# Expert weight loads split along the contraction instead of the columns, and expert token indices issued a pair ahead

A Trainium2 kernel in raw Bass, reviewed for correctness before it was run.

## The reference

~~~python
import math
import jax
import jax.numpy as jnp
from jax import lax
import numpy as np
D_MODEL = 2048
BATCH = 1
SEQ = 256
DEPTH = 1
DEC_BATCH = 8
DEC_SEQ = 16
PAST_LEN = 512
CHUNK = 64
CONV_WIDTH = 4
RMS_EPS = 1e-6
SSM_INNER = D_MODEL
SSM_HEAD_DIM = 64
SSM_HEADS = SSM_INNER // SSM_HEAD_DIM
SSM_GROUPS = 4
SSM_HEADS_PER_GROUP = SSM_HEADS // SSM_GROUPS
SSM_STATE = 128
SSM_CONV_DIM = SSM_INNER + 2 * SSM_GROUPS * SSM_STATE
LRU_WIDTH = D_MODEL
LRU_BLOCKS = 16
LRU_BLOCK_WIDTH = LRU_WIDTH // LRU_BLOCKS
LRU_C = 8.0
N_EXPERT_GROUPS = 4
EXPERTS_PER_GROUP = 8
N_EXPERTS = N_EXPERT_GROUPS * EXPERTS_PER_GROUP
TOP_K = 2
EXPERT_FF = D_MODEL // 4
MOE_BLOCK = 256
PLE_DIM = 256
OFF_Z = SSM_INNER
OFF_XBC = OFF_Z + SSM_CONV_DIM
OFF_DT = OFF_XBC + SSM_HEADS
OFF_GY = OFF_DT + LRU_WIDTH
OFF_XL = OFF_GY + LRU_WIDTH
OFF_GM = OFF_XL + D_MODEL
IN_DIM = OFF_GM + D_MODEL
kernel_name = 'hybrid_ssd_rglru_hiermoe_stream_step'
def _rms_norm(x, g):
    x32 = x.astype(jnp.float32)
    y = x32 * lax.rsqrt(jnp.mean(x32 * x32, axis=-1, keepdims=True) + RMS_EPS)
    return (y * g.astype(jnp.float32)).astype(x.dtype)
def _causal_conv(x, buf, w, bias):
    xp = jnp.concatenate([buf.astype(x.dtype), x], axis=1)
    y = lax.conv_general_dilated(xp, w[:, None, :].astype(x.dtype), window_strides=(1,), padding='VALID',
                                 dimension_numbers=('NWC', 'WIO', 'NWC'), feature_group_count=x.shape[-1])
    return y + bias.astype(x.dtype), xp[:, -(CONV_WIDTH - 1):]
def _ssd(x, dt, a_neg, bm, cm, h0):
    f32 = jnp.float32
    b, L = x.shape[:2]
    G, HG, P, N = SSM_GROUPS, SSM_HEADS_PER_GROUP, SSM_HEAD_DIM, SSM_STATE
    pad = (-L) % CHUNK
    c = (L + pad) // CHUNK
    def chunked(t):
        t = jnp.pad(t.astype(f32), [(0, 0), (0, pad)] + [(0, 0)] * (t.ndim - 2))
        return t.reshape((b, c, CHUNK) + t.shape[2:])
    xc = chunked(x).reshape(b, c, CHUNK, G, HG, P)
    dtc = chunked(dt).reshape(b, c, CHUNK, G, HG)
    bc = chunked(bm)
    cc = chunked(cm)
    a_cum = jnp.cumsum(dtc * a_neg.astype(f32).reshape(G, HG), axis=2)
    causal = jnp.tril(jnp.ones((CHUNK, CHUNK), dtype=bool))[None, None, :, :, None, None]
    seg = a_cum[:, :, :, None] - a_cum[:, :, None, :]
    decay_in = jnp.exp(jnp.where(causal, seg, -jnp.inf))
    xdt = xc * dtc[..., None]
    cb = jnp.einsum('bclgn,bcsgn->bclsg', cc, bc)
    y_diag = jnp.einsum('bclsg,bclsgh,bcsghp->bclghp', cb, decay_in, xdt)
    decay_out = jnp.exp(a_cum[:, :, -1:] - a_cum)
    chunk_states = jnp.einsum('bcsgn,bcsgh,bcsghp->bcghpn', bc, decay_out, xdt)
    chunk_decay = jnp.exp(a_cum[:, :, -1])
    def step(h, inp):
        dec, st = inp
        return dec[..., None, None] * h + st, h
    h_last, h_prev = lax.scan(step, h0.astype(f32).reshape(b, G, HG, P, N),
                              (jnp.moveaxis(chunk_decay, 1, 0), jnp.moveaxis(chunk_states, 1, 0)))
    h_prev = jnp.moveaxis(h_prev, 0, 1)
    y_off = jnp.einsum('bclgn,bcghpn,bclgh->bclghp', cc, h_prev, jnp.exp(a_cum))
    y = (y_diag + y_off).reshape(b, c * CHUNK, SSM_HEADS, P)[:, :L]
    return y, h_last.reshape(b, SSM_HEADS, P, N)
def _rg_lru(x, h0, w_a, b_a, w_x, b_x, lam):
    f32 = jnp.float32
    b, L, _ = x.shape
    x32 = x.astype(f32)
    xb = x32.reshape(b, L, LRU_BLOCKS, LRU_BLOCK_WIDTH)
    r = jax.nn.sigmoid(jnp.einsum('blnk,nkj->blnj', xb, w_a.astype(f32)).reshape(b, L, LRU_WIDTH) + b_a.astype(f32))
    i = jax.nn.sigmoid(jnp.einsum('blnk,nkj->blnj', xb, w_x.astype(f32)).reshape(b, L, LRU_WIDTH) + b_x.astype(f32))
    log_a = -LRU_C * r * jax.nn.softplus(-lam.astype(f32))
    a = jnp.exp(log_a)
    u = jnp.sqrt(-jnp.expm1(2.0 * log_a)) * (i * x32)
    u = u.at[:, 0].add(a[:, 0] * h0.astype(f32))
    def combine(left, right):
        a_l, u_l = left
        a_r, u_r = right
        return a_l * a_r, a_r * u_l + u_r
    _, h = lax.associative_scan(combine, (a, u), axis=1)
    return h, h[:, -1]
def _hier_moe(x2, w_rg, b_rg, w_re, b_re, w_gate, w_up, w_down):
    f32 = jnp.float32
    T = x2.shape[0]
    x32 = x2.astype(f32)
    g_prob = jax.nn.softmax(x32 @ w_rg.astype(f32) + b_rg.astype(f32), axis=-1)
    g_w, g_idx = lax.top_k(g_prob, 1)
    e_logit = (x32 @ w_re.astype(f32) + b_re.astype(f32)).reshape(T, N_EXPERT_GROUPS, EXPERTS_PER_GROUP)
    e_logit = jnp.take_along_axis(e_logit, g_idx[:, :, None], axis=1)[:, 0]
    e_w, e_local = lax.top_k(jax.nn.softmax(e_logit, axis=-1), TOP_K)
    e_w = e_w / jnp.sum(e_w, axis=-1, keepdims=True)
    weight = (g_w * e_w).reshape(-1)
    expert = (g_idx * EXPERTS_PER_GROUP + e_local).reshape(-1).astype(jnp.int32)
    n_assign = T * TOP_K
    blk = max(8, min(MOE_BLOCK, n_assign // N_EXPERTS))
    n_blocks = -(-n_assign // blk) + N_EXPERTS
    order = jnp.argsort(expert)
    sorted_e = expert[order]
    token = (order // TOP_K).astype(jnp.int32)
    counts = jnp.bincount(expert, length=N_EXPERTS)
    padded = (counts + blk - 1) // blk * blk
    pad_end = jnp.cumsum(padded)
    pad_start = pad_end - padded
    seg_start = jnp.cumsum(counts) - counts
    dest = pad_start[sorted_e] + jnp.arange(n_assign) - seg_start[sorted_e]
    row_token = jnp.zeros((n_blocks * blk,), jnp.int32).at[dest].set(token)
    block_expert = jnp.minimum(jnp.searchsorted(pad_end, jnp.arange(n_blocks) * blk, side='right'), N_EXPERTS - 1)
    def expert_block(args):
        rows, e = args
        xb = x2[rows]
        hdn = jax.nn.silu(xb @ w_gate[e]) * (xb @ w_up[e])
        return hdn @ w_down[e]
    ys = lax.map(expert_block, (row_token.reshape(n_blocks, blk), block_expert)).reshape(n_blocks * blk, -1)
    contrib = ys[dest] * weight[order][:, None].astype(ys.dtype)
    return jnp.zeros_like(x2).at[token].add(contrib)
def _layer(x, p, ssm0, sconv0, lru0, lconv0, lp):
    f32 = jnp.float32
    b, L, _ = x.shape
    xn = _rms_norm(x, lp['g_mix'])
    proj = xn @ lp['w_in']
    z, xbc, dt_raw, gate_y, x_lru, gate_m, gate_r = jnp.split(proj, [OFF_Z, OFF_XBC, OFF_DT, OFF_GY, OFF_XL, OFF_GM], axis=-1)
    xbc, sconv_new = _causal_conv(xbc, sconv0, lp['conv_m_w'], lp['conv_m_b'])
    xbc = jax.nn.silu(xbc)
    xs, bm, cm = jnp.split(xbc, [SSM_INNER, SSM_INNER + SSM_GROUPS * SSM_STATE], axis=-1)
    xs = xs.reshape(b, L, SSM_HEADS, SSM_HEAD_DIM)
    dt = jax.nn.softplus(dt_raw.astype(f32) + lp['dt_bias'].astype(f32))
    y_ssm, ssm_new = _ssd(xs, dt, -jnp.exp(lp['a_log'].astype(f32)),
                          bm.reshape(b, L, SSM_GROUPS, SSM_STATE), cm.reshape(b, L, SSM_GROUPS, SSM_STATE), ssm0)
    y_ssm = y_ssm + lp['d_skip'].astype(f32)[:, None] * xs.astype(f32)
    y_ssm = _rms_norm(y_ssm.reshape(b, L, SSM_INNER) * jax.nn.silu(z.astype(f32)), lp['g_ssm']).astype(x.dtype)
    o_m = y_ssm @ lp['w_out_m']
    xl, lconv_new = _causal_conv(x_lru, lconv0, lp['conv_r_w'], lp['conv_r_b'])
    h, lru_new = _rg_lru(xl, lru0, lp['w_lru_a'], lp['b_lru_a'], lp['w_lru_x'], lp['b_lru_x'], lp['lru_lambda'])
    o_r = (h.astype(x.dtype) * jax.nn.gelu(gate_y)) @ lp['w_out_r']
    mixed = jax.nn.sigmoid(gate_m) * o_m + jax.nn.sigmoid(gate_r) * o_r
    x = x + mixed @ lp['w_o']
    xn2 = _rms_norm(x, lp['g_ffn'])
    x = x + _hier_moe(xn2.reshape(b * L, D_MODEL), lp['w_router_group'], lp['b_router_group'],
                      lp['w_router_expert'], lp['b_router_expert'], lp['w_exp_gate'], lp['w_exp_up'],
                      lp['w_exp_down']).reshape(b, L, D_MODEL)
    ple_gate = jax.nn.sigmoid(_rms_norm(x, lp['g_ple']) @ lp['w_ple_gate'])
    x = x + ple_gate * (p.astype(x.dtype) @ lp['w_ple'])
    return x, ssm_new, sconv_new, lru_new, lconv_new
def setup_inputs(seed: int = 0) -> dict:
    key = jax.random.key(seed)
    ks = iter(jax.random.split(key, 64))
    def nrm(shape, scale):
        return jax.random.normal(next(ks), shape, jnp.float32) * scale
    def gain(shape):
        return 1.0 + nrm(shape, 0.02)
    dt0 = jnp.exp(jax.random.uniform(next(ks), (DEPTH, SSM_HEADS), jnp.float32, math.log(1e-3), math.log(1e-1)))
    a0 = jax.random.uniform(next(ks), (DEPTH, LRU_WIDTH), jnp.float32, 0.9, 0.999)
    return {
        'x_prompt': nrm((BATCH, SEQ, D_MODEL), 1.0),
        'x_sample': nrm((DEC_BATCH, DEC_SEQ, D_MODEL), 1.0),
        'state_ssm': nrm((DEPTH, DEC_BATCH, SSM_HEADS, SSM_HEAD_DIM, SSM_STATE), 0.5),
        'state_ssm_conv': nrm((DEPTH, DEC_BATCH, CONV_WIDTH - 1, SSM_CONV_DIM), 1.0),
        'state_lru': nrm((DEPTH, DEC_BATCH, LRU_WIDTH), 0.5),
        'state_lru_conv': nrm((DEPTH, DEC_BATCH, CONV_WIDTH - 1, LRU_WIDTH), 1.0),
        'p_prompt': nrm((DEPTH, BATCH, SEQ, PLE_DIM), 1.0),
        'p_sample': nrm((DEPTH, DEC_BATCH, DEC_SEQ, PLE_DIM), 1.0),
        'g_mix': gain((DEPTH, D_MODEL)),
        'w_in': nrm((DEPTH, D_MODEL, IN_DIM), D_MODEL ** -0.5),
        'conv_m_w': nrm((DEPTH, CONV_WIDTH, SSM_CONV_DIM), 0.5),
        'conv_m_b': nrm((DEPTH, SSM_CONV_DIM), 0.01),
        'dt_bias': dt0 + jnp.log(-jnp.expm1(-dt0)),
        'a_log': jnp.log(jax.random.uniform(next(ks), (DEPTH, SSM_HEADS), jnp.float32, 1.0, 16.0)),
        'd_skip': gain((DEPTH, SSM_HEADS)),
        'g_ssm': gain((DEPTH, SSM_INNER)),
        'w_out_m': nrm((DEPTH, SSM_INNER, D_MODEL), SSM_INNER ** -0.5),
        'conv_r_w': nrm((DEPTH, CONV_WIDTH, LRU_WIDTH), 0.5),
        'conv_r_b': nrm((DEPTH, LRU_WIDTH), 0.01),
        'w_lru_a': nrm((DEPTH, LRU_BLOCKS, LRU_BLOCK_WIDTH, LRU_BLOCK_WIDTH), LRU_BLOCK_WIDTH ** -0.5),
        'b_lru_a': nrm((DEPTH, LRU_WIDTH), 0.01),
        'w_lru_x': nrm((DEPTH, LRU_BLOCKS, LRU_BLOCK_WIDTH, LRU_BLOCK_WIDTH), LRU_BLOCK_WIDTH ** -0.5),
        'b_lru_x': nrm((DEPTH, LRU_WIDTH), 0.01),
        'lru_lambda': jnp.log(a0) - jnp.log1p(-a0),
        'w_out_r': nrm((DEPTH, LRU_WIDTH, D_MODEL), LRU_WIDTH ** -0.5),
        'w_o': nrm((DEPTH, D_MODEL, D_MODEL), D_MODEL ** -0.5),
        'g_ffn': gain((DEPTH, D_MODEL)),
        'w_router_group': nrm((DEPTH, D_MODEL, N_EXPERT_GROUPS), D_MODEL ** -0.5),
        'b_router_group': nrm((DEPTH, N_EXPERT_GROUPS), 0.01),
        'w_router_expert': nrm((DEPTH, D_MODEL, N_EXPERTS), D_MODEL ** -0.5),
        'b_router_expert': nrm((DEPTH, N_EXPERTS), 0.01),
        'w_exp_gate': nrm((DEPTH, N_EXPERTS, D_MODEL, EXPERT_FF), D_MODEL ** -0.5),
        'w_exp_up': nrm((DEPTH, N_EXPERTS, D_MODEL, EXPERT_FF), D_MODEL ** -0.5),
        'w_exp_down': nrm((DEPTH, N_EXPERTS, EXPERT_FF, D_MODEL), EXPERT_FF ** -0.5),
        'g_ple': gain((DEPTH, D_MODEL)),
        'w_ple_gate': nrm((DEPTH, D_MODEL, D_MODEL), D_MODEL ** -0.5),
        'w_ple': nrm((DEPTH, PLE_DIM, D_MODEL), PLE_DIM ** -0.5),
        'g_final': gain((D_MODEL,)),
    }
def reference(x_prompt, x_sample, state_ssm, state_ssm_conv, state_lru, state_lru_conv, p_prompt, p_sample,
              g_mix, w_in, conv_m_w, conv_m_b, dt_bias, a_log, d_skip, g_ssm, w_out_m,
              conv_r_w, conv_r_b, w_lru_a, b_lru_a, w_lru_x, b_lru_x, lru_lambda, w_out_r, w_o,
              g_ffn, w_router_group, b_router_group, w_router_expert, b_router_expert,
              w_exp_gate, w_exp_up, w_exp_down, g_ple, w_ple_gate, w_ple, g_final):
    bp = x_prompt.shape[0]
    hp = x_prompt
    hs = x_sample
    ssm_p, sconv_p, lru_p, lconv_p = [], [], [], []
    ssm_s, sconv_s, lru_s, lconv_s = [], [], [], []
    for i in range(DEPTH):
        lp = {
            'g_mix': g_mix[i], 'w_in': w_in[i], 'conv_m_w': conv_m_w[i], 'conv_m_b': conv_m_b[i],
            'dt_bias': dt_bias[i], 'a_log': a_log[i], 'd_skip': d_skip[i], 'g_ssm': g_ssm[i],
            'w_out_m': w_out_m[i], 'conv_r_w': conv_r_w[i], 'conv_r_b': conv_r_b[i],
            'w_lru_a': w_lru_a[i], 'b_lru_a': b_lru_a[i], 'w_lru_x': w_lru_x[i], 'b_lru_x': b_lru_x[i],
            'lru_lambda': lru_lambda[i], 'w_out_r': w_out_r[i], 'w_o': w_o[i], 'g_ffn': g_ffn[i],
            'w_router_group': w_router_group[i], 'b_router_group': b_router_group[i],
            'w_router_expert': w_router_expert[i], 'b_router_expert': b_router_expert[i],
            'w_exp_gate': w_exp_gate[i], 'w_exp_up': w_exp_up[i], 'w_exp_down': w_exp_down[i],
            'g_ple': g_ple[i], 'w_ple_gate': w_ple_gate[i], 'w_ple': w_ple[i],
        }
        zero_ssm = jnp.zeros((bp, SSM_HEADS, SSM_HEAD_DIM, SSM_STATE), jnp.float32)
        zero_sconv = jnp.zeros((bp, CONV_WIDTH - 1, SSM_CONV_DIM), x_prompt.dtype)
        zero_lru = jnp.zeros((bp, LRU_WIDTH), jnp.float32)
        zero_lconv = jnp.zeros((bp, CONV_WIDTH - 1, LRU_WIDTH), x_prompt.dtype)
        hp, a1, a2, a3, a4 = _layer(hp, p_prompt[i], zero_ssm, zero_sconv, zero_lru, zero_lconv, lp)
        ssm_p.append(a1)
        sconv_p.append(a2)
        lru_p.append(a3)
        lconv_p.append(a4)
        hs, b1, b2, b3, b4 = _layer(hs, p_sample[i], state_ssm[i], state_ssm_conv[i], state_lru[i], state_lru_conv[i], lp)
        ssm_s.append(b1)
        sconv_s.append(b2)
        lru_s.append(b3)
        lconv_s.append(b4)
    y_prompt = _rms_norm(hp, g_final)
    y_sample = _rms_norm(hs, g_final)
    return (y_prompt, y_sample,
            jnp.stack(ssm_p), jnp.stack(sconv_p), jnp.stack(lru_p), jnp.stack(lconv_p),
            jnp.stack(ssm_s), jnp.stack(sconv_s), jnp.stack(lru_s), jnp.stack(lconv_s))
_drawn_inputs = setup_inputs
def setup_inputs(seed=0):
    import zlib
    import numpy as np
    out = dict(_drawn_inputs(seed))
    spreads = {}
    factors = {'conv_m_b': 3.534,
     'd_skip': 11.897,
     'b_lru_a': 24.334,
     'b_lru_x': 8.0,
     'b_router_group': 35.755,
     'b_router_expert': 4.625,
     'g_ple': 42.863,
     'g_final': 8.101}
    for name, (base, spread) in spreads.items():
        noise = np.random.default_rng([zlib.crc32(name.encode()), seed]).standard_normal(out[name].shape)
        drawn = base * np.exp(spread * noise) if base else spread * noise
        out[name] = jnp.asarray(drawn.astype(out[name].dtype))
    for name, factor in factors.items():
        out[name] = (out[name] * factor).astype(out[name].dtype)
    return out
~~~

## The kernel before

This version passed the check below.

Parts that the change does not touch are left out, as marked.

~~~python
import concourse.bass as bass
from concourse import mybir
from contextlib import ExitStack
PARAM_DMAS, CONSTS = 13, 14
SSD_LINKS, LRU_LINKS = 50, 24
D = 2048
KC = D // 128
SEQ, NSEQ, SLEN = 256, 8, 16
T = SEQ + NSEQ * SLEN
NT = T // 128
HEADS, HP, NST, GROUPS = 32, 64, 128, 4
HPG = HEADS // GROUPS
XBC = D + 2 * GROUPS * NST
TAPS = 4
HIST = TAPS - 1
PADDED = HIST + SEQ + NSEQ * (HIST + SLEN)
CONV = PADDED - HIST
S0 = SEQ + HIST
SPAD = SLEN + HIST
OFF_Z, OFF_X = 0, D
OFF_B, OFF_C = OFF_X + D, OFF_X + D + GROUPS * NST
OFF_DT = OFF_X + XBC
OFF_GY = OFF_DT + HEADS
OFF_XL = OFF_GY + D
OFF_GM = OFF_XL + D
OFF_GR = OFF_GM + D
EG, EPG = 4, 8
NE = EG * EPG
FF = D // 4
FC = FF // 128
SLOTS = 64
PASSES = T // SLOTS
PAIRS = NE // 2
PLE = 256
EPS = 1e-6
SLAB = 256
SLABF = KC * SLAB
BIG = 1.0e30
P_GMIX, P_GFFN, P_GPLE, P_GSSM = 0, 16, 32, 48
P_BA, P_BX, P_LAM, P_CB = 64, 80, 96, 112
P_CW = 152
P_CR = P_CW + TAPS * 24
P_ROWS = P_CR + TAPS * 16
NCONV = 40
C_DT, C_CUM, C_DD, C_DDF = 0, 3, 6, 9
def hybrid_stream_step(nc, a, outs, scr):
    fp32, i32, fp16 = mybir.dt.float32, mybir.dt.int32, mybir.dt.float16
    ALU, ACT, AX = mybir.AluOpType, mybir.ActivationFunctionType, mybir.AxisListType
# ... lines 49 to 52 left out
    with ctx:
        arena = ctx.enter_context(nc.sbuf_tensor("arena", [128, 53200], fp32))
        banks = [ctx.enter_context(nc.psum_tensor(f"bank{i}", [128, 512], fp32)) for i in range(8)]
        def sem(name):
            return ctx.enter_context(nc.semaphore(name))
# ... lines 58 to 66 left out
        RING, RA, RY, RH, RT = 0, 6 * SLABF, 6 * SLABF + 6144, 6 * SLABF + 2 * 6144, 6 * SLABF + 3 * 6144
# ... lines 68 to 71 left out
        Y = v3(arena[:, RY:RY + 6144], KC)
        H = v3(arena[:, RH:RH + 6144], KC)
# ... lines 74 to 109 left out
        BT, CT = rh.take(T), rh.take(T)
# ... lines 111 to 163 left out
        L = v3(rr.take(NT * 36), NT)
# ... lines 165 to 214 left out
        def cols(w, at):
            return w[0, :, ds(at, SLAB)].rearrange("(k p) c -> p k c", p=128)
        class Chain:
            def __init__(self, eng, s):
# ... lines 219 to 237 left out
        def pstreams(ap):
            return ap[:, S0:PADDED].rearrange("p (b t) -> p b t", t=SPAD)
        lru_rows = slot[5][:, 1536:1664]
        tail_rows = arena[0:27, 4 * SLABF:4 * SLABF + NCONV * 128]
        ss_c, ms_c, rt_c, rstd_c = 128, 140, 152, 164
# ... lines 243 to 246 left out
        def _(sp):
            for t in range(NT):
                src = a["x_prompt"][0, t * 128:(t + 1) * 128, :] if t < 2 else a["x_sample"].rearrange("b s d -> (b s) d")
                sp.dma_start(x_in[:, t, :], src).then_inc(x_loaded, 16)
            sp.dma_start(w_dt, w_in[0, :, OFF_DT:OFF_DT + HEADS].rearrange("(k p) c -> p k c", p=128)).then_inc(dt_loaded, 16)
            def load_slab(parity, w, at, used, count):
                sp.wait_ge(used, count)
                sp.sem_inc(wait_stop, 1)
                sp.dma_start(slab[parity], cols(w, at)).then_inc(slab_loaded[parity], 16)
            with sp.Fori(0, GROUPS) as g:
                sp.wait_ge(dt_done, 1)
                sp.wait_ge(proj_done, 10 * g + 1)
                for n, off in enumerate((OFF_B, OFF_C)):
                    sp.dma_start(slab[2][:, :, n * 128:(n + 1) * 128],
                                 w_in[0, :, ds(g * NST + off, NST)].rearrange("(k p) c -> p k c", p=128)).then_inc(side_loaded, 16)
                load_slab(0, w_in, g * 512 + OFF_X, proj_done, 10 * g + 1)
                load_slab(1, w_in, g * 512 + OFF_X + SLAB, proj_done, 10 * g + 2)
                sp.wait_ge(cum_stored, 16)
                sp.wait_ge(dt_tr, 1)
                sp.wait_ge(y_done, 4 * g + 1)
                sp.wait_ge(y_mm, 4 * g + 1)
                sp.dma_start(decay, acum_d[ds(g * HPG, HPG), :].partition_broadcast(128)).then_inc(cum_loaded, 16)
                for half in range(2):
                    sp.dma_start(growth[half * 64:(half + 1) * 64, :, :],
                                 acum_d[ds(g * HPG, HPG), :].rearrange("(j h) t -> h j t", h=2)[half].partition_broadcast(64)
                                 ).then_inc(cum_loaded, 16)
                load_slab(0, w_in, g * 512 + OFF_Z, proj_done, 10 * g + 6)
                load_slab(1, w_in, g * 512 + OFF_Z + SLAB, proj_done, 10 * g + 8)
            with sp.Fori(0, GROUPS) as g:
                sp.wait_ge(proj_done, 34)
                sp.wait_ge(l_mm, 4 * g + 1)
                for n, name in enumerate(("w_lru_a", "w_lru_x")):
                    sp.dma_start(lw[:, 4 * n:4 * n + 4, :], a[name][0, ds(g * 4, 4), :, :].rearrange("n k j -> k n j")).then_inc(side_loaded, 16)
                load_slab(0, w_in, g * 512 + OFF_XL, proj_done, 8 * g + 40)
                load_slab(1, w_in, g * 512 + OFF_XL + SLAB, proj_done, 8 * g + 42)
                load_slab(0, w_in, g * 512 + OFF_GY, proj_done, 8 * g + 44)
                load_slab(1, w_in, g * 512 + OFF_GY + SLAB, proj_done, 8 * g + 46)
            sp.wait_ge(proj_done, 74)
            with sp.Fori(0, 8) as i:
                load_slab(0, w_in, i * SLAB + OFF_GM, mix_mm, 8 * i + 1)
                load_slab(1, a["w_out_m"], i * SLAB, mix_mm, 8 * i + 2)
                load_slab(0, w_in, i * SLAB + OFF_GR, mix_mm, 8 * i + 4)
                load_slab(1, a["w_out_r"], i * SLAB, mix_mm, 8 * i + 6)
            sp.wait_ge(mix_mm, 66)
            with sp.Fori(0, 4) as i:
                load_slab(0, a["w_o"], i * 512, wo_mm, 6 * i + 1)
                load_slab(1, a["w_o"], i * 512 + SLAB, wo_mm, 6 * i + 3)
            sp.wait_ge(pass_ready, 1)
            n_pass = sp.value_load(npass_i[0:1, 0:1], min_val=1, max_val=PASSES)
            sp.wait_ge(mix_done, KC + 2)
            sp.wait_ge(wo_mm, 27)
            sp.wait_ge(n_tr, 24)
            sp.wait_ge(xn_stored, NT * 16)
            sp.wait_ge(tails_stored, 96)
            with sp.Fori(0, n_pass) as p:
                sp.wait_ge(comb_done, p * (2 * NT) + 1)
                sp.sem_inc(wait_stop, 1)
                with sp.Fori(0, NE) as e:
                    for s in range(6):
                        sp.wait_ge(e_step, (p * NE + e) * 8 + (1, 2, 3, 4, 6, 8)[s])
                        if s < 4:
                            w = a["w_exp_gate" if s < 2 else "w_exp_up"]
                            src = w[0, ds(e, 1), :, (s % 2) * SLAB:(s % 2 + 1) * SLAB].rearrange("o (k p) c -> p (o k) c", p=128)
                            dst = slab[s]
                        else:
                            src = a["w_exp_down"][0, ds(e, 1), :, (s - 4) * 1024:(s - 3) * 1024].rearrange("o (k p) c -> p (o k) c", p=128)
                            dst = v3(slot[s], FC)
                        sp.dma_start(dst, src).then_inc(ew_loaded[s], 16)
            sp.wait_ge(e_step, n_pass * (8 * NE) + 8)
            sp.dma_start(w_ple_sb, a["w_ple"][0].rearrange("(k p) c -> p k c", p=128)).then_inc(ple_in, 16)
            sp.dma_start(gfin, a["g_final"].partition_broadcast(128)).then_inc(gfin_in, 16)
            sp.wait_ge(comb_done, n_pass * (2 * NT) + 1)
            sp.sem_inc(wait_stop, 1)
            with sp.Fori(0, 4) as i:
                for s in range(2):
                    sp.wait_ge(ple_mm, 6 * i + 3 * s + 1)
                    sp.dma_start(slab[s], cols(a["w_ple_gate"], i * 512 + s * SLAB)).then_inc(pslab[s], 16)
        @block.gpsimd
        def _(pool):
            n = 0
            def rows(src, at, count):
                done = 0
                while done < count:
                    r = at + done
                    m = min(count - done, 128 - r % 128)
                    pool.dma_start(prow[r % 128:r % 128 + m, r // 128, :], src[done:done + m, :]).then_inc(params_in, 16)
                    done += m
                    nonlocal n
                    n += 1
            r16 = lambda ap: ap.rearrange("o (c p) -> (o c) p", p=128)
            pool.memset(slot[5][:, 0:384], 0.0).then_inc(consts_ready, 1)
            pool.wait_ge(consts_ready, 1)
            for name, at in (("g_mix", P_GMIX), ("g_ffn", P_GFFN), ("g_ple", P_GPLE), ("g_ssm", P_GSSM),
                             ("b_lru_a", P_BA), ("b_lru_x", P_BX), ("lru_lambda", P_LAM)):
                rows(r16(a[name]), at, 16)
            rows(r16(a["conv_m_b"]), P_CB, 24)
            rows(r16(a["conv_r_b"]), P_CB + 24, 16)
            rows(a["conv_m_w"].rearrange("o k (c p) -> (o k c) p", p=128), P_CW, 96)
            rows(a["conv_r_w"].rearrange("o k (c p) -> (o k c) p", p=128), P_CR, 64)
            assert n == PARAM_DMAS, n
# ... lines 347 to 366 left out
            pool.memset(rmask[:, SEQ:T].rearrange("p (c t) -> p c t", t=SLEN)[:, :, 0:1], 0.0).then_inc(consts_ready, 1)
            pool.iota(iota64, pattern=[[1, 64]], base=0, channel_multiplier=0, allow_small_or_imprecise_dtypes=True).then_inc(consts_ready, 1)
            assert CONSTS == 14
            pool.dma_start(hist_rows[:, 0:XBC], a["state_ssm_conv"][0].rearrange("b k c -> (b k) c")).then_inc(setup_in, 16)
# ... lines 371 to 373 left out
            pool.dma_start(dcol[:, 1:2], a["a_log"].rearrange("o h -> h o")).then_inc(setup_in, 16)
            for half in range(2):
                pool.dma_start(dskip[half * 64:(half + 1) * 64, :],
                               a["d_skip"][0].rearrange("(c h) -> h c", h=2)[half].partition_broadcast(64),
                               allow_slow_non_contiguous=True).then_inc(setup_in, 16)
            pool.wait_ge(dt_step, 3)
            pool.dma_start(acum_d, cumT).then_inc(cum_stored, 16)
# ... lines 381 to 399 left out
            for t in range(NT):
                src = a["x_prompt"][0, t * 128:(t + 1) * 128, :] if t < 2 else a["x_sample"].rearrange("b s d -> (b s) d")
                pool.dma_start(x_res[:, t, :], src).then_inc(x_again, 16)
            pool.dma_start(w_r[:, :, 0:EG], a["w_router_group"][0].rearrange("(k p) c -> p k c", p=128)).then_inc(router_in, 16)
            pool.dma_start(w_r[:, :, EG:36], a["w_router_expert"][0].rearrange("(k p) c -> p k c", p=128)).then_inc(router_in, 16)
            pool.dma_start(rbias[:, 0:EG], a["b_router_group"][0].partition_broadcast(128)).then_inc(router_in, 16)
            pool.dma_start(rbias[:, EG:36], a["b_router_expert"][0].partition_broadcast(128)).then_inc(router_in, 16)
            pool.iota(ie32, pattern=[[1, NE]], base=0, channel_multiplier=0, allow_small_or_imprecise_dtypes=True).then_inc(consts_ready, 1)
            pool.iota(ir32, pattern=[[-1, NE]], base=100, channel_multiplier=0, allow_small_or_imprecise_dtypes=True).then_inc(consts_ready, 1)
            pool.iota(tokid, pattern=[[128, NT]], base=0, channel_multiplier=1, allow_small_or_imprecise_dtypes=True).then_inc(consts_ready, 1)
            for t in range(NT):
                pool.wait_ge(n_scaled, NT + t + 1)
# ... lines 412 to 431 left out
            for t in range(NT):
                src = a["p_prompt"][0, 0, t * 128:(t + 1) * 128, :] if t < 2 else a["p_sample"][0].rearrange("b s d -> (b s) d")
                pool.dma_start(p_in[:, t, :], src).then_inc(p_loaded, 16)
        @block.scalar
        def _(act):
            A = nc.scalar.activation
# ... lines 438 to 442 left out
            act.sem_inc(l_sig, 2)
            def square_tile(n, src):
                if n >= 2:
                    act.wait_ge(n_tr, 4 * (n - 1))
                if n >= 5:
                    act.wait_ge(xn_stored, 16 * min(n - 4, NT))
                A(nrm[n % 2], src, ACT.Square, accum_out=sm[:, ss_c + n:ss_c + n + 1]).then_inc(n_sq, 1)
                act.wait_ge(n_ms, n + 1)
                A(sm[:, rt_c + n:rt_c + n + 1], sm[:, ms_c + n:ms_c + n + 1], ACT.Sqrt).then_inc(n_rt, 1)
# ... lines 452 to 546 left out
            with act.Fori(0, 8) as i:
                for src, dst in ((0, sg_m), (2, sg_r)):
                    for cc in range(2):
                        act.wait_ge(mix_mm, 8 * i + 2 * src + cc + 3)
                        act.wait_ge(mix_done, 2 * i + cc + 1)
                        A(dst[cc], banks[2 * src + cc][:, 0:T], ACT.Sigmoid).then_inc(mix_sig, 1)
            act.wait_ge(tails_stored, 96)
            for t in range(NT):
# ... lines 555 to 562 left out
            with act.Fori(0, n_pass) as p:
                act.wait_ge(comb_done, p * (2 * NT) + 1)
                with act.Fori(0, PAIRS) as q:
                    for x in range(2):
                        E = p * NE + 2 * q + x
                        act.wait_ge(e_step, 8 * E + 8 + 2)
                        act.wait_ge(gu_done, E + 1)
                        A(hsil[x], v3(banks[2 * x][:, 0:256], FC), ACT.Silu).then_inc(gu_act, 1)
                        for b in range(4):
                            act.wait_ge(e_step, 8 * E + 8 + 5 + b)
                            if b % 2 == 0:
                                act.wait_ge(yrow_out[b // 2], 16 * E + 1)
                            A(yrow[0:SLOTS, b // 2, (b % 2) * 512:(b % 2) * 512 + 512], banks[6 + b % 2][0:SLOTS, :], ACT.Copy).then_inc(dn_free, 1)
                            if b % 2 == 1:
                                act.wait_ge(dn_free, 4 * E + b + 3)
                                act.dma_start(y_d[ds((2 * q + x) * SLOTS, SLOTS), (b // 2) * 1024:(b // 2 + 1) * 1024],
                                              yrow[0:SLOTS, b // 2, :]).then_inc(yrow_out[b // 2], 16)
            for t in range(NT):
                act.wait_ge(comb_done, n_pass * (2 * NT) + 1)
# ... lines 582 to 585 left out
            with act.Fori(0, 4) as i:
                for n in range(6):
                    act.wait_ge(ple_mm, 6 * i + n + 4)
                    act.wait_ge(ple_done, 6 * i + n + 5)
                    A(gsig[n % 2], banks[n][:, 0:SLAB], ACT.Sigmoid).then_inc(ple_sig, 1)
            for t in range(NT):
                act.wait_ge(ple_done, 24 + 6)
# ... lines 593 to 600 left out
                dst = y_p[0, t * 128:(t + 1) * 128, :] if t < 2 else y_s.rearrange("b s d -> (b s) d")
                act.dma_start(dst, yfin[t % 2]).then_inc(f_out[t % 2], 16)
            act.wait_ge(f_out[0], 32)
            act.wait_ge(f_out[1], 16)
# ... lines 605 to 608 left out
        def _(dve):
            V = nc.vector
            link = Chain(dve, dch)
            TT, TS, STT = V.tensor_tensor, V.tensor_scalar, V.scalar_tensor_tensor
# ... lines 613 to 620 left out
            V.memset(ss_acc, 0.0)
            def norm_tile(n, src, gain, dst, t):
                dve.wait_ge(n_sq, n + 1)
                TS(sm[:, ms_c + n:ms_c + n + 1], sm[:, ss_c + n:ss_c + n + 1], 1.0 / D, EPS, ALU.mult, ALU.add).then_inc(n_ms, 1)
                dve.wait_ge(n_rt, n + 1)
                rstd = sm[:, rstd_c + n:rstd_c + n + 1]
                link(V.reciprocal(rstd, sm[:, rt_c + n:rt_c + n + 1]))
                TS(nrm[n % 2], src, rstd, None, ALU.mult).then_inc(n_scaled, 1)
                for b in range(4):
                    dve.wait_ge(n_tr, 4 * n + b + 1)
# ... lines 631 to 791 left out
            with dve.Fori(0, 4) as i:
                for n in range(6):
                    dve.wait_ge(wo_mm, 6 * i + n + 4)
                    xr = x_res[:, n % 3, ds(i * 512 + (n // 3) * SLAB, SLAB)]
                    TT(xr, xr, banks[n][:, 0:SLAB], ALU.add).then_inc(wo_done, 1)
            dve.wait_ge(wo_done, 24 + 6)
            for t in range(NT):
# ... lines 799 to 802 left out
            R = lambda c: rcol[:, c, :]
# ... lines 804 to 840 left out
            link(V.tensor_reduce(rrow[:, 0:1], banks[6][:, 0:NE], AX.X, ALU.max))
            link(TS(rrow[:, 8:8 + PASSES], iota64[:, 0:PASSES], float(SLOTS), None, ALU.mult))
            link(TT(rrow[:, 8:8 + PASSES], rrow[:, 0:1].broadcast_to([128, PASSES]), rrow[:, 8:8 + PASSES], ALU.is_gt))
            link(V.tensor_reduce(rrow[:, 1:2], rrow[:, 8:8 + PASSES], AX.X, ALU.add))
            for k, oh in enumerate((oh1, oh2)):
                link(TT(c1, oh, spread_mid(ie32, NT), ALU.mult))
                link(V.tensor_reduce(R(12 + 2 * k), c1, AX.X, ALU.add))
                link(TT(c1, oh, rankm, ALU.mult))
                link(V.tensor_reduce(R(13 + 2 * k), c1, AX.X, ALU.add))
                link(TS(R(12 + 2 * k), R(12 + 2 * k), float(SLOTS), None, ALU.mult))
            link(STT(rankm, Msel, 1000.0, rankm, ALU.mult, ALU.add))
            link(TS(rankm, rankm, 1000.0, None, ALU.subtract))
            link(V.memset(idx_all, 0))
            V.tensor_copy(npass_i[:, 0:1], rrow[:, 1:2]).then_inc(pass_ready, 1)
            dve.wait_ge(pass_ready, 1)
            n_pass = dve.value_load(npass_i[0:1, 0:1], min_val=1, max_val=PASSES)
            dve.sem_inc(xe_evac, 2)
            mlink = Chain(dve, mch)
            with dve.Fori(0, n_pass) as p:
                mlink.loop(p, 14)
                for t in range(NT):
                    last = TT(pick[:, t, :].rearrange("p (e s) -> p e s", s=SLOTS), spread(rankm[:, t, :], SLOTS),
                              spread_mid(iota64, NE), ALU.is_equal)
                last.then_inc(pick_ready, 1)
                dve.wait_ge(pick_ready, p + 1)
                mlink(TS(rankm, rankm, float(SLOTS), None, ALU.subtract))
                for k in range(2):
                    expert, rank = R(12 + 2 * k), R(13 + 2 * k)
                    mlink(TS(R(17), rank, float(SLOTS), None, ALU.is_lt))
                    mlink(STT(R(17), rank, 0.0, R(17), ALU.is_ge, ALU.mult))
                    mlink(TT(R(18), expert, rank, ALU.add))
                    mlink(TT(R(18), R(18), R(17), ALU.mult))
                    V.tensor_copy(ridx[:, k * NT:(k + 1) * NT], R(18))
                    mlink(TT(pweight[:, k, :], eweight[:, k, :], R(17), ALU.mult))
                    mlink(TS(rank, rank, float(SLOTS), None, ALU.subtract))
                dve.wait_ge(idx_mm, p * PAIRS + PAIRS)
                mlink(V.tensor_copy(idx_all[:, 0:PAIRS], banks[0][:, 0:PAIRS]))
                def next_tokens(n, q):
                    V.tensor_copy(idx_cur, idx_all[:, ds(q, 1)] if not isinstance(q, int) else idx_all[:, q:q + 1]).then_inc(idx_ready, 1)
                    for b in range(4):
                        dve.wait_ge(xe_tr, n * 4 + b + 2)
                        TT(xe[:, 4 * b:4 * b + 4, :], v3(banks[4 + b % 2][:, :], 4),
                           spread(pcol[:, P_GFFN + 4 * b:P_GFFN + 4 * b + 4], 128), ALU.mult).then_inc(xe_evac, 1)
                next_tokens(p * (PAIRS + 1), 0)
                with dve.Fori(0, PAIRS) as q:
                    for x in range(2):
                        E = p * NE + 2 * q + x
                        dve.wait_ge(e_step, 8 * E + 8 + 4)
                        dve.wait_ge(gu_act, E + 2)
                        dve.wait_ge(e_step, 8 * E + 8)
                        TT(hid[x], hsil[x], v3(banks[2 * x + 1][:, 0:256], FC), ALU.mult).then_inc(gu_done, 1)
                    next_tokens(p * (PAIRS + 1) + q + 1, q + 1)
                for n in range(2 * NT):
                    k, t = n % 2, n // 2
                    dve.wait_ge(comb_in[n % 2], p * (16 * NT) + 16 * (n // 2 + 1))
                    STT(x_res[:, t, :], cg[n % 2], pweight[:, k, t:t + 1], x_res[:, t, :], ALU.mult, ALU.add).then_inc(comb_done, 1)
                    dve.wait_ge(comb_done, p * (2 * NT) + n + 2)
                mlink.end(1, 14)
            for t in range(NT):
                norm_tile(2 * NT + t, x_res[:, t, :], P_GPLE, xn2T, t)
            with dve.Fori(0, 4) as i:
                for n in range(6):
                    dve.wait_ge(ple_sig, 6 * i + n + 1)
                    xr = x_res[:, n % 3, ds(i * 512 + (n // 3) * SLAB, SLAB)]
                    TT(gsig[n % 2], gsig[n % 2], banks[n][:, SLAB:2 * SLAB], ALU.mult).then_inc(ple_step, 1)
                    dve.wait_ge(ple_step, 6 * i + n + 1)
                    TT(xr, xr, gsig[n % 2], ALU.add).then_inc(ple_done, 1)
            for t in range(NT):
                dve.wait_ge(f_sq, t + 1)
                TS(sm[:, 4 + t:5 + t], sm[:, t:t + 1], 1.0 / D, EPS, ALU.mult, ALU.add).then_inc(f_ms, 1)
                dve.wait_ge(f_rt, t + 1)
                V.reciprocal(sm[:, 12 + t:13 + t], sm[:, 8 + t:9 + t]).then_inc(f_rc, 1)
                dve.wait_ge(f_rc, t + 1)
                STT(yfin[t % 2], x_res[:, t, :], sm[:, 12 + t:13 + t], gfin, ALU.mult, ALU.mult).then_inc(f_ok, 1)
        @block.tensor
        def _(pe):
            mm, tr = nc.tensor.matmul, nc.tensor.transpose
            pe.sem_inc(proj_done, 2)
            for started in (y_mm, l_mm, xe_tr):
                pe.sem_inc(started, 1)
            pe.sem_inc(mix_mm, 2)
            pe.sem_inc(wo_mm, 3)
            pe.sem_inc(ple_mm, 3)
            pe.sem_inc(e_step, 8)
            pe.wait_ge(consts_ready, CONSTS)
            pe.wait_ge(params_in, 16 * PARAM_DMAS)
            for b in range(3):
                last = tr(banks[6][:, 128 * b:128 * b + 128], prow[:, b, :], ident)
# ... lines 929 to 947 left out
            for k in range(KC):
                last = mm(banks[4][0:HEADS, 0:T], w_dt[:, k, :], xnT[:, k, :], start=(k == 0), stop=(k == KC - 1))
            last.then_inc(dt_done, 1)
            def dt_columns():
                pe.wait_ge(dt_step, 5)
                for n, (src, t) in enumerate([(dtT, 0), (dtT, 1), (dtT, 2), (cumT, 0), (cumT, 1), (cumT, 2),
                                              (ddT, 0), (ddT, 1), (ddT, 2), (ddfT, 0)]):
                    last = tr(banks[5][:, 32 * n:32 * n + 32], src[:, t * 128:(t + 1) * 128], ident[0:32, 0:32])
                last.then_inc(dt_tr, 1)
            dt_columns()
            with pe.Fori(0, GROUPS) as g:
                def group_slab(m, w):
                    for c in range(2):
                        pe.wait_ge(proj_free, 10 * g + m + c + 1)
                        for k in range(KC):
                            last = mm(banks[(m + c) % 2][:, 0:T], w[:, k, c * 128:(c + 1) * 128], xnT[:, k, :],
                                      start=(k == 0), stop=(k == KC - 1))
                        last.then_inc(proj_done, 1)
                pe.wait_ge(side_loaded, 32 * g + 32)
                group_slab(0, slab[2])
                pe.wait_ge(slab_loaded[0], 32 * g + 16)
                group_slab(2, slab[0])
                pe.wait_ge(slab_loaded[1], 32 * g + 16)
                group_slab(4, slab[1])
                pe.wait_ge(slab_loaded[0], 32 * g + 32)
                group_slab(6, slab[0])
                pe.wait_ge(silu_done, 6 * g + 6 + 2)
                pe.wait_ge(y_free, 4 * g + 1)
                pe.wait_ge(hn_done, 4 * g + 1)
                for t in range(NT):
                    last = mm(banks[2][:, t * 128:(t + 1) * 128], BT[:, t * 128:(t + 1) * 128], CT[:, t * 128:(t + 1) * 128],
                              start=True, stop=True)
                last.then_inc(aux_done, 1)
                for t in range(NT):
# ... lines 982 to 987 left out
                pe.wait_ge(slab_loaded[1], 32 * g + 32)
                group_slab(8, slab[1])
                pe.wait_ge(aux_evac, 3 * g + 3)
                mm(banks[7][:, :], Btok[:, 0, :], x_dd[:, 0, :], start=True, stop=True).then_inc(hT0_done, 1)
                for j in range(4):
                    mm(banks[3][:, j * 128:(j + 1) * 128], x_ddf[:, j * 128:(j + 1) * 128], Btok[:, 0, :], start=True, stop=False)
                    last = mm(banks[3][:, j * 128:(j + 1) * 128], x_dd[:, 1, j * 128:(j + 1) * 128], Btok[:, 1, :], start=False, stop=True)
                last.then_inc(pst_done, 1)
# ... lines 996 to 998 left out
                for j in range(4):
# ... lines 1000 to 1015 left out
                    pe.wait_ge(hn_done, 4 * g + j + 1)
                    for half in range(2):
                        last = mm(banks[6 + half][:, :], x_dd[:, 2, j * 128:(j + 1) * 128], Bseg[:, 4 * half:4 * half + 4, :],
                                  start=True, stop=True)
                    last.then_inc(st_mm, 1)
            with pe.Fori(0, GROUPS) as g:
                for s in range(4):
                    pe.wait_ge(slab_loaded[s % 2], 32 * g + (s // 2) * 16 + 128 + 16)
                    for c in range(2):
                        m = 2 * s + c
                        pe.wait_ge(proj_free, 8 * g + m + 41)
                        for k in range(KC):
                            last = mm(banks[m % 2][:, 0:T], slab[s % 2][:, k, c * 128:(c + 1) * 128], xnT[:, k, :],
                                      start=(k == 0), stop=(k == KC - 1))
                        last.then_inc(proj_done, 1)
# ... lines 1031 to 1034 left out
                for m in range(4):
                    pe.wait_ge(l_sig, 4 * g + m + 1)
                    b = 2 + 2 * (m % 2)
                    mm(banks[b][:, 0:T], lw[:, m, :], xl[:, m, :], start=True, stop=True)
                    mm(banks[b + 1][:, 0:T], lw[:, 4 + m, :], xl[:, m, :], start=True, stop=True).then_inc(l_mm, 1)
            pe.wait_ge(l_done, GROUPS + 1)
            for q in range(10):
# ... lines 1042 to 1049 left out
            pe.wait_ge(l_sig, KC + 2)
            mm(banks[5][:, 0:T], ones, ss_acc, start=True, stop=True).then_inc(rs_mm, 1)
            pe.wait_ge(rs_ms, 1)
            pe.wait_ge(tails_evac, 12)
            pe.wait_ge(proj_free, 72 + 2)
            with pe.Fori(0, 8) as i:
                for s, rhs in enumerate((xnT, Y, xnT, H)):
                    pe.wait_ge(slab_loaded[s % 2], 32 * i + (s // 2) * 16 + 256 + 16)
                    for cc in range(2):
                        pe.wait_ge(mix_done, 2 * i + cc + 1)
                        for k in range(KC):
                            last = mm(banks[2 * s + cc][:, 0:T], slab[s % 2][:, k, cc * 128:(cc + 1) * 128], rhs[:, k, :],
                                      start=(k == 0), stop=(k == KC - 1))
                        last.then_inc(mix_mm, 1)
            pe.wait_ge(mix_done, KC + 2)
            with pe.Fori(0, 4) as i:
                for s in range(2):
                    pe.wait_ge(slab_loaded[s], 16 * i + 512 + 16)
                    for t in range(NT):
                        pe.wait_ge(wo_done, 6 * i + 3 * s + t + 1)
                        for k in range(KC):
                            last = mm(banks[3 * s + t][:, 0:SLAB], mixed[:, k, t * 128:(t + 1) * 128], slab[s][:, k, :],
                                      start=(k == 0), stop=(k == KC - 1))
                        last.then_inc(wo_mm, 1)
# ... lines 1074 to 1077 left out
            for t in range(NT):
                for k in range(KC):
                    last = mm(banks[4][:, t * 36:t * 36 + 36], xn2T[:, k, t * 128:(t + 1) * 128], w_r[:, k, :],
                              start=(k == 0), stop=(k == KC - 1))
            last.then_inc(r_mm, 1)
            pe.wait_ge(r_step, 1)
            for t in range(NT):
                for s in range(t + 1):
                    mm(banks[5][:, t * NE:(t + 1) * NE], before if s == t else ones, Msel[:, s, :], start=(s == 0), stop=(s == t))
            for t in range(NT):
                last = mm(banks[6][:, 0:NE], ones, Msel[:, t, :], start=(t == 0), stop=(t == NT - 1))
            last.then_inc(rank_mm, 1)
            pe.wait_ge(pass_ready, 1)
            n_pass = pe.value_load(npass_i[0:1, 0:1], min_val=1, max_val=PASSES)
            with pe.Fori(0, n_pass) as p:
                pe.wait_ge(pick_ready, p + 1)
                pe.wait_ge(gu_act, p * NE + 1)
                pe.sem_inc(wait_stop, 1)
                with pe.Fori(0, PAIRS) as q:
                    for t in range(NT):
                        last = mm(banks[0][:, ds(q, 1)], pick[:, t, ds(q * 128, 128)], tokid16[:, t:t + 1], start=(t == 0), stop=(t == NT - 1))
                    last.then_inc(idx_mm, 1)
                def tokens_T(n):
                    pe.wait_ge(gathered, n * 16 + 16)
                    for b in range(4):
                        pe.wait_ge(xe_evac, n * 4 + b + 1)
                        for q4 in range(4):
                            last = tr(banks[4 + b % 2][:, q4 * 128:(q4 + 1) * 128], xg[:, (4 * b + q4) * 128:(4 * b + q4 + 1) * 128], ident)
                        last.then_inc(xe_tr, 1)
                tokens_T(p * (PAIRS + 1))
                with pe.Fori(0, PAIRS) as q:
                    for x in range(2):
                        E = p * NE + 2 * q + x
                        pe.wait_ge(xe_evac, (p * (PAIRS + 1) + q) * 4 + 4 + 2)
                        pe.wait_ge(gu_done, E + 1)
                        for s in range(4):
                            pe.wait_ge(ew_loaded[s], 16 * E + 16)
                            for c in range(2):
                                f = 2 * (s % 2) + c
                                for k in range(KC):
                                    last = mm(banks[2 * x + s // 2][:, f * SLOTS:(f + 1) * SLOTS], slab[s][:, k, c * 128:(c + 1) * 128],
                                              xe[:, k, x * SLOTS:(x + 1) * SLOTS], start=(k == 0), stop=(k == KC - 1))
                            last.then_inc(e_step, 1)
                        if x == 1:
                            tokens_T(p * (PAIRS + 1) + q + 1)
                        pe.wait_ge(gu_done, E + 2)
                        for b in range(4):
                            if b % 2 == 0:
                                pe.wait_ge(ew_loaded[4 + b // 2], 16 * E + 16)
                            pe.wait_ge(dn_free, 4 * E + b + 1)
                            wd = v3(slot[4 + b // 2], FC)
                            for f in range(FC):
                                last = mm(banks[6 + b % 2][0:SLOTS, :], hid[x][:, f, :], wd[:, f, (b % 2) * 512:(b % 2) * 512 + 512],
                                          start=(f == 0), stop=(f == FC - 1))
                            last.then_inc(e_step, 1)
            for t in range(NT):
                norm_T(2 * NT + t)
            pe.wait_ge(p_loaded, 16 * NT)
            for h in range(2):
                for t in range(NT):
                    last = tr(banks[4 + h][:, t * 128:(t + 1) * 128], p_in[:, t, h * 128:(h + 1) * 128], ident)
            last.then_inc(p_T, 1)
            pe.wait_ge(p_evac, 2)
            pe.wait_ge(n_evac, 36 + 4)
            pe.wait_ge(ple_in, 16)
            with pe.Fori(0, 4) as i:
                for s in range(2):
                    pe.wait_ge(pslab[s], 16 * i + 16)
                    for t in range(NT):
                        pe.wait_ge(ple_done, 6 * i + 3 * s + t + 1)
                        bank = banks[3 * s + t]
                        for k in range(KC):
                            mm(bank[:, 0:SLAB], xn2T[:, k, t * 128:(t + 1) * 128], slab[s][:, k, :], start=(k == 0), stop=(k == KC - 1))
                        for k in range(2):
                            last = mm(bank[:, SLAB:2 * SLAB], pT[:, k, t * 128:(t + 1) * 128], w_ple_sb[:, k, ds(i * 512 + s * SLAB, SLAB)],
                                      start=(k == 0), stop=(k == 1))
                        last.then_inc(ple_mm, 1)
_INS = ['x_prompt', 'x_sample', 'state_ssm', 'state_ssm_conv', 'state_lru', 'state_lru_conv', 'p_prompt', 'p_sample',
# ... lines 1156 to 1159 left out
_OUTS = [(1, SEQ, D), (NSEQ, SLEN, D),
         (1, 1, HEADS, HP, NST), (1, 1, HIST, XBC), (1, 1, D), (1, 1, HIST, D),
         (1, NSEQ, HEADS, HP, NST), (1, NSEQ, HIST, XBC), (1, NSEQ, D), (1, NSEQ, HIST, D)]
def kernel(**inputs):
# ... lines 1164 to 1170 left out
    for name in _INS:
        x = _np.ascontiguousarray(inputs[name])
        arrays[f"in_{name}_dram"] = x
        ins[name] = nc.dram_tensor(f"in_{name}_dram", x.shape, _mybir.dt.from_np(x.dtype), kind="ExternalInput").ap()
    outs = [nc.dram_tensor(f"out_{i}_dram", s, f32, kind="ExternalOutput").ap() for i, s in enumerate(_OUTS)]
    scratch = [nc.dram_tensor(n, s, f32).ap() for n, s in
               (("cumulated_decays", (HEADS, T)), ("normalised_rows", (T, D)), ("expert_rows", (NE * SLOTS, D)))]
    hybrid_stream_step(nc, ins, outs, scratch)
    r = _run(nc, [arrays], core_ids=[0])
    return tuple(r.results[0][f"out_{i}_dram"] for i in range(len(_OUTS)))
~~~

## The change

Each gate or up projection of an expert is now loaded as two halves of the contraction, so a weight row arrives as one 2 KiB run instead of two 1 KiB runs. The tensor engine keeps four 64-column partial sums open in one PSUM bank over the two halves. Separately, the vector engine publishes the next pair's token indices at the top of a trip, so that the gather runs under the current pair's matmuls.

~~~diff
--- before.py
+++ after.py
@@ -305,10 +305,10 @@
                     for s in range(6):
                         sp.wait_ge(e_step, (p * NE + e) * 8 + (1, 2, 3, 4, 6, 8)[s])
                         if s < 4:
                             w = a["w_exp_gate" if s < 2 else "w_exp_up"]
-                            src = w[0, ds(e, 1), :, (s % 2) * SLAB:(s % 2 + 1) * SLAB].rearrange("o (k p) c -> p (o k) c", p=128)
-                            dst = slab[s]
+                            src = w[0, ds(e, 1), (s % 2) * (D // 2):(s % 2 + 1) * (D // 2), :].rearrange("o (k p) c -> p (o k) c", p=128)
+                            dst = v3(slot[s], KC // 2)
                         else:
                             src = a["w_exp_down"][0, ds(e, 1), :, (s - 4) * 1024:(s - 3) * 1024].rearrange("o (k p) c -> p (o k) c", p=128)
                             dst = v3(slot[s], FC)
                         sp.dma_start(dst, src).then_inc(ew_loaded[s], 16)
@@ -874,23 +874,26 @@
                     mlink(TT(pweight[:, k, :], eweight[:, k, :], R(17), ALU.mult))
                     mlink(TS(rank, rank, float(SLOTS), None, ALU.subtract))
                 dve.wait_ge(idx_mm, p * PAIRS + PAIRS)
                 mlink(V.tensor_copy(idx_all[:, 0:PAIRS], banks[0][:, 0:PAIRS]))
-                def next_tokens(n, q):
+                def next_indices(q):
                     V.tensor_copy(idx_cur, idx_all[:, ds(q, 1)] if not isinstance(q, int) else idx_all[:, q:q + 1]).then_inc(idx_ready, 1)
+                def next_tokens(n):
                     for b in range(4):
                         dve.wait_ge(xe_tr, n * 4 + b + 2)
                         TT(xe[:, 4 * b:4 * b + 4, :], v3(banks[4 + b % 2][:, :], 4),
                            spread(pcol[:, P_GFFN + 4 * b:P_GFFN + 4 * b + 4], 128), ALU.mult).then_inc(xe_evac, 1)
-                next_tokens(p * (PAIRS + 1), 0)
+                next_indices(0)
+                next_tokens(p * (PAIRS + 1))
                 with dve.Fori(0, PAIRS) as q:
+                    next_indices(q + 1)
                     for x in range(2):
                         E = p * NE + 2 * q + x
                         dve.wait_ge(e_step, 8 * E + 8 + 4)
                         dve.wait_ge(gu_act, E + 2)
                         dve.wait_ge(e_step, 8 * E + 8)
                         TT(hid[x], hsil[x], v3(banks[2 * x + 1][:, 0:256], FC), ALU.mult).then_inc(gu_done, 1)
-                    next_tokens(p * (PAIRS + 1) + q + 1, q + 1)
+                    next_tokens(p * (PAIRS + 1) + q + 1)
                 for n in range(2 * NT):
                     k, t = n % 2, n // 2
                     dve.wait_ge(comb_in[n % 2], p * (16 * NT) + 16 * (n // 2 + 1))
                     STT(x_res[:, t, :], cg[n % 2], pweight[:, k, t:t + 1], x_res[:, t, :], ALU.mult, ALU.add).then_inc(comb_done, 1)
@@ -1111,13 +1114,14 @@
                         pe.wait_ge(xe_evac, (p * (PAIRS + 1) + q) * 4 + 4 + 2)
                         pe.wait_ge(gu_done, E + 1)
                         for s in range(4):
                             pe.wait_ge(ew_loaded[s], 16 * E + 16)
-                            for c in range(2):
-                                f = 2 * (s % 2) + c
-                                for k in range(KC):
-                                    last = mm(banks[2 * x + s // 2][:, f * SLOTS:(f + 1) * SLOTS], slab[s][:, k, c * 128:(c + 1) * 128],
-                                              xe[:, k, x * SLOTS:(x + 1) * SLOTS], start=(k == 0), stop=(k == KC - 1))
+                            half, w8 = s % 2, v3(slot[s], KC // 2)
+                            for f in range(FC):
+                                for k in range(KC // 2):
+                                    last = mm(banks[2 * x + s // 2][:, f * SLOTS:(f + 1) * SLOTS], w8[:, k, f * 128:(f + 1) * 128],
+                                              xe[:, 8 * half + k, x * SLOTS:(x + 1) * SLOTS], start=(half == 0 and f == 0 and k == 0),
+                                              stop=(half == 1 and k == KC // 2 - 1), skip_group_check=True)
                             last.then_inc(e_step, 1)
                         if x == 1:
                             tokens_T(p * (PAIRS + 1) + q + 1)
                         pe.wait_ge(gu_done, E + 2)
~~~

## The check

The check is the build for the chip, then a run in the instruction-level simulator with its race detector on. The run must end, and the outputs must be finite and agree with the reference within bounds. The ways it can end:

A. it passes
B. a data race: two accesses to the same memory (SBUF, PSUM or DRAM) that nothing orders, a PSUM bank conflict among them
C. a semaphore race: a wait that different increments can meet, or an increment or clear that is not ordered with a wait and can change what the wait sees
D. deadlock or hang: instructions wait on each other for ever, whether the build finds the cycle, the simulator stops, or the run times out
E. NaN or inf turns up in an output or on the way
F. wrong values: finite, but they differ from the reference by more than the check allows
G. a read of memory that was never written or still holds another tile's data, or an access out of bounds
H. the build refuses the kernel: no space, an operand or instruction that the hardware rules do not allow, or a check of the builder such as low-precision accumulation
I. the chip stops the program with an error

## The review, before the run

**PSUM accumulation (highest risk).**
- Bank `2 * x + s // 2` now holds four interleaved sums across two slabs. `start` is true only for `half == 0 and f == 0 and k == 0`.
- The Trainium skill's PSUM page says a starting matmul clears the written-bits of the whole 2 KiB bank on the quadrants it writes. All outputs here cover 128 partitions, so all four quadrants are cleared.
- For f = 1..3, the first matmul has `start=False`. It finds its 64 columns clear, overwrites them and sets the bits. The remaining k and all of half 1 then add.
- A `start` on every f would have been wrong, since it would clear the earlier sums' bits. This code does not do that.
- Between s=0 and s=1 nothing else writes the bank. Transposes use 4 and 5, the down projection uses 6 and 7, and `idx_mm` uses bank 0 only at the top of a pass, before the pair loop.
- Each f gets `stop` at its last k of half 1, and `skip_group_check=True` covers the interleaving.

**Index mapping.**
- Slab s carries rows `half*1024 + k*128 + p`. The moving operand is `xe[:, 8 * half + k, ...]`, which holds the same rows.
- Weight columns `f*128:(f+1)*128` land in PSUM columns `f*64`. The old `f = 2 * (s % 2) + c` selected the same columns.
- Each f still sums k = 0..15 in order, so the numerics do not change.
- `v3(slot[s], KC // 2)` is 8 × 512 = 4096 = `SLABF`, so the load fits its slot exactly.

**Weight ring.**
- One `e_step` per s is kept. For expert E and s < 4, SP waits for `8E + s + 1`. With the initial 8, that value is reached when expert E-1 has finished slab s.
- PE waits `ew_loaded[s] >= 16 * E + 16`, with one DMA in flight per slot. Safe.

**ACT and DVE readers.**
- ACT reads bank 2x at `8 * E + 8 + 2`, which follows both gate halves. DVE reads bank 2x+1 at `8 * E + 8 + 4`, which follows both up halves.
- Bank reuse still waits on `gu_done`. Safe.

**Earlier index publication.**
- `next_indices(q + 1)` overwrites `idx_cur`, and the gather it triggers overwrites `xg`.
- It follows `next_tokens` for index q of the pass in DVE program order. That call's b=3 wait is `xe_tr >= 4n + 5`. With the initial 1, this means all four transposes of gather n are complete.
- PE starts those transposes only after `gathered >= n * 16 + 16`. So gather n has finished reading `idx_cur` and writing `xg`, and PE has finished reading `xg`.
- The same chain leaves only one increment of `gathered` in flight.
- Counts per pass stay at 1 + 16 = 17 index publications and 17 token rounds. The last publication reads column 16 of `idx_all`, as before.

**`xe` overwrite.** DVE still writes the next `xe` only after `xe_tr` of the next round. PE issues that round after the x = 1 gate and up matmuls.

**Deadlock.** Moving the publication earlier adds no wait. PE's third transpose group needs DVE's first evacuation. DVE gets there after the x=1 product, whose slabs PE has already finished. `mlink` still counts 1 + 12 + 1 = 14.

**Aliasing.** The gather now overlaps the `hsil` writes, which it did not before. The layout lines are left out. `hsil` and `xg` sharing bytes would be a new race, but nothing shown suggests it.

**Least trusted place.** The new `src` merges `(o k)` where o has count 1 and stride 2048·512. The eight k blocks now span only 1024·512, so the pair is no longer contiguous by stride. A rearrange that ignores size-1 dims accepts this; a strict one refuses it at build. The old gate source and the down source were exactly contiguous, so neither proves the case. A count-1 dim contributes no step, so acceptance is the likelier outcome. `skip_group_check` must also be a keyword of `matmul`.

A 82%, B 4%, C 1%, D 2%, E 1%, F 3%, G 1%, H 5%, I 1%

Forecast: A

## The result

The version passed the check.

## Which parts matter

Each of these was run through the same check:

- the change without its part at lines 309 to 310 (from `src = w[0, ds(e, 1), :, (s % 2) * SLAB:(s % 2 + 1) * SLAB].rearrange("`) of the kernel before: gave wrong values ("output 0 (1, 256, 2048): relative error 3.096e-01 (under 2e-2 is asked for); farthest at (0, 71, 1714): -17.6995792388916 for 6.090670585632324 / output 1 (8, 16, 2048): relative error 3.054e-01 (under 2e-2 is asked for); farthest at (5, 12, 350): 4.5519819259643555 for -20.530860900878906 / output 2 (1, 1, 32, 64, 128): relative error 1.380e-05 (under 2e-2 is asked for); farthest at (0, 0, 14, 5, 95): 1.9088038206100464 for 1.9088456630706787")
- the change without its part at lines 1115 to 1119 (from `for c in range(2):`) of the kernel before: gave wrong values ("output 0 (1, 256, 2048): relative error 3.079e-01 (under 2e-2 is asked for); farthest at (0, 49, 253): 5.026797294616699 for 34.064979553222656 / output 1 (8, 16, 2048): relative error 3.067e-01 (under 2e-2 is asked for); farthest at (1, 2, 519): 6.146963596343994 for -19.852628707885742 / output 2 (1, 1, 32, 64, 128): relative error 1.380e-05 (under 2e-2 is asked for); farthest at (0, 0, 14, 5, 95): 1.9088038206100464 for 1.9088456630706787")

## Why

**Load and matmul must agree on the layout.** This is the one place where runs decide.
- The new load puts contraction rows `half*1024 + k*128 + p` and all 512 columns of `w` into slot s, viewed as `v3(slot[s], KC // 2)`. The matmul reads `w8[:, k, f * 128:(f + 1) * 128]` against `xe[:, 8 * half + k, ...]`, which are the same rows.
- Old and new slab layouts both fill 4096 words per partition (16 × 256 or 8 × 512), so a mismatch is neither a space error nor an access out of bounds.
- With the load left out, the old layout is read through the new view. At k = 0, f = 2 the matmul starts at flat word 256, which is old block k = 1. Rows 128..255 of the weight then meet rows 0..127 of `xe`. The run gave "relative error 3.096e-01" on output 0.
- With the matmul part left out, the mismatch is reversed, and the run gave "relative error 3.079e-01". In both runs output 2 stayed at 1.380e-05.

**Four partial sums open in one bank.**
- Over two slabs, bank `2 * x + s // 2` holds f = 0..3 at columns `f * SLOTS`. The only start is `start=(half == 0 and f == 0 and k == 0)`.
- By the Trainium skill's page "PSUM — Partial Sum Buffer", a starting matmul clears the written-bits of the whole 2 KiB bank on the quadrants it writes. The first matmuls of f = 1..3 therefore find clear bits and overwrite, and everything later adds.
- A start at k = 0 of every f in half 0 would be the natural slip. The start of f = 3 would clear the bits of f = 0..2, and half 1 would overwrite their first halves. Not run.
- ACT's wait at `8 * E + 8 + 2` follows both gate slabs, and DVE's at `8 * E + 8 + 4` follows both up slabs, so neither reads a half sum.

**Weight slots.** SP waits for `(p * NE + e) * 8 + (1, 2, 3, 4, 6, 8)[s]`. `e_step` starts at 8, so 8E + s + 1 for s < 4 means that expert E-1 has finished slab s. The rewritten loop keeps one `last.then_inc(e_step, 1)` per s; one per f would have let loads overwrite live weights. Not run.

**Indices published a pair ahead.**
- `next_indices(q + 1)` follows `next_tokens` of round n in DVE order. The last wait of that call is `xe_tr` ≥ 4n + 5. With the initial 1, this means four transpose groups in each of n + 1 rounds.
- PE began round n after `gathered` ≥ 16n + 16. Hence gather n is done with `idx_cur`, and PE is done with `xg`.
- Publishing two pairs ahead would break that chain. Not run.
- Each pass still has 1 + 16 = 17 publications and 17 token rounds.
- No wait was added. PE's third transpose group waits for DVE's first evacuation, and DVE reaches that evacuation after slabs that PE has already finished.

**Not settled.** No run removes the index part, and none changes the start pattern or drops `skip_group_check=True` on its own; the run without the matmul part reverts both together with the indexing. The Pool's gather code is among the lines left out, so its own waits are not visible. Neither a speed gain from 2 KiB runs nor one from the earlier gather is shown.

## On a chip

The "PSUM — Partial Sum Buffer" page of the Trainium skill reports the bank-wide clearing of written-bits as measured on trn2, and gives the one-start idiom for groups on disjoint columns as one that works, so the accumulation should carry over. No run on a chip is shown, and nothing shown measures the time of the longer weight runs or of the earlier gather.

## The review in hindsight

The forecast was right. The deciding step was "All outputs here cover 128 partitions, so all four quadrants are cleared", followed by the trace of f = 1..3 through overwrite and then add. The index mapping check covered exactly the pairing that the two runs with a part left out later broke.

The place it trusted least, the merge of `(o k)` with a count-1 `o`, was accepted by the build, as was `skip_group_check`.

One gap is real but harmless. Under "Aliasing" it named only the `hsil` writes as newly overlapping the gather. The `hid` writes and the `yrow` copies for x = 0 also used to finish before the publication and now come after it, and the tensor engine's reads of `xe` can now run beside the gather. The pass with the race detector on found no conflict there.

## What to carry to other kernels

When a load's layout changes while its size stays the same, check the load and its consumer as a pair, index by index: each one left out alone here built, ran to the end and was wrong by a relative error of about 0.3. When several partial sums are open at once in one PSUM bank on the same quadrants, count the starts: on trn2 a start clears the written-bits of the whole bank on the quadrants written, so of the matmuls of those sums only the first issued there may carry one, and the sums need disjoint columns. When a publication moves earlier, find the wait before it that proves the previous round has let go of each buffer, and list the reads and writes that now overlap.
